# A change to a kernel

A Trainium2 kernel in raw Bass. Each change is traced through the code before it is run; then its result is given, and at the end why.

## The inputs

From the reference program:

~~~python
D_MODEL = 1024
BATCH = 1
SEQ = 512
DEPTH = 2
N_HEADS = 16
N_KV_GROUPS = 2
HEADS_PER_GROUP = N_HEADS // N_KV_GROUPS
HEAD_DIM = 64
N_KV_PARTS = 6
N_BRANCH = 3
L_CMP = 32
STRIDE_CMP = 16
L_SLC = 64
N_SEL = 16
WINDOW = 512
Q_CHUNK = 64
CONV_WIDTH = 31
FFN_HIDDEN = -(-(8 * D_MODEL) // (3 * 256)) * 256
EPS = 1e-6
NEG = -1e30
FORCE = 1e9
CHUNK = 64
N_MEM = 256
A_GROUPS = 4
A_GROUP_DIM = 128
A_WIDTH = A_GROUPS * A_GROUP_DIM
A_BLOCK = 128
FOX_HEADS = 8
FOX_HEAD_DIM = 64
FOX_WIDTH = FOX_HEADS * FOX_HEAD_DIM
Q_BLOCK = 128
POOL_WINDOWS = (2, 4, 8, 16)
POOL_GROUP_DIM = 128
POOL_WIDTH = len(POOL_WINDOWS) * POOL_GROUP_DIM
CONV_WIDTH_2 = 512
CONV_K = 3
MIX_WIDTH = 1024
EVEN_IN = 2 * A_WIDTH + 3 * FOX_WIDTH + FOX_HEADS
ODD_IN = POOL_WIDTH + 3 * CONV_WIDTH_2
XA_HEADS = 4
XA_HEAD_DIM = 128
XA_WIDTH = XA_HEADS * XA_HEAD_DIM
D_FF = -(-(8 * D_MODEL) // (3 * 256)) * 256
N_EVEN = (DEPTH + 1) // 2
N_ODD = DEPTH // 2
_drawn_inputs = setup_inputs
def setup_inputs(seed=0):
    out = dict(first_inputs(seed))
    for name, value in second_inputs(seed + 1).items():
        if name != "x":
            out[name + "_2"] = value
    return out
def setup_inputs(seed=0):
    import zlib
    import numpy as np
    out = dict(_drawn_inputs(seed))
    spreads = {}
    factors = {'a_ln_b': 2.719,
     'cmp_pos_k': 8.0,
     'b_norm': 3.994,
     'g_xa_2': 8.0,
     'g_mem_2': 5.565,
     'xa_gq_2': 8.0,
     'xa_gk_2': 8.0,
     'e_g_qn_2': 6.368,
     'e_g_kn_2': 5.733,
     'o_s_pool_2': 3.029}
    for name, (base, spread) in spreads.items():
        noise = np.random.default_rng([zlib.crc32(name.encode()), seed]).standard_normal(out[name].shape)
        drawn = base * np.exp(spread * noise) if base else spread * noise
        out[name] = __import__('jax').numpy.asarray(drawn.astype(out[name].dtype))
    for name, factor in factors.items():
        out[name] = (out[name] * factor).astype(out[name].dtype)
    return out
~~~

## The kernel

This version passes the check below. Parts that the changes do not touch are left out, as marked.

~~~python
from contextlib import ExitStack
import numpy as np
import concourse.bass as bass
from concourse import mybir
F32 = mybir.dt.float32
FR = mybir.dt.float32r
ALU = mybir.AluOpType
ACT = mybir.ActivationFunctionType
AXX = mybir.AxisListType.X
P = 128
S = 512
NT = S // P
D = 1024
KD = D // P
F = 2816
KF = F // P
# ... lines 17 to 19 left out
XAH = 4
# ... lines 21 to 31 left out
SLOTS = 4
PANEL = 1024
ARENA = 88
RING_BANKS = 4
# ... lines 36 to 50 left out
    def __init__(self, sem):
        self.sem, self.total = sem, 0
# ... lines 53 to 56 left out
def after(eng, signal, value):
    if isinstance(value, int) and value <= 0:
        return
    eng.wait_ge(signal.sem, value)
# ... lines 61 to 74 left out
        self.wh = self.place("wh", [P, SLOTS, PANEL], FR)
        self.wl = self.place("wl", [P, SLOTS, PANEL], FR)
        self.xh_at = self.at
        self.xh = self.place("xh", [P, KD, S], FR)
        self.xl_at = self.at
        self.xl = self.place("xl", [P, KD, S], FR)
# ... lines 81 to 99 left out
        self.psum = ctx.enter_context(nc.psum_tensor("psum", [P, 8, S], F32))
        self.landed = [Signal(ctx.enter_context(nc.semaphore(f"landed{i}"))) for i in range(SLOTS)]
        self.weights_high = self.flag("weights_high")
        self.weights_split = self.flag("weights_split")
        self.panels_used = self.flag("panels_used")
        self.banks_freed = self.flag("banks_freed")
# ... lines 106 to 119 left out
    def flag(self, name):
        if name not in self.flags:
            self.flags[name] = Signal(self.ctx.enter_context(self.nc.semaphore(name)))
        return self.flags[name]
    def col(self, name, i=0):
        return self.cols[:, bass.ds(AT[name] + i, 1)]
# ... lines 126 to 132 left out
        slot = n0 % SLOTS
# ... lines 134 to 136 left out
        slot = n0 % SLOTS
# ... lines 138 to 142 left out
        slot = n0 % SLOTS
# ... lines 144 to 155 left out
def three(nc, out, ah, al, bh, bl, start, stop):
    nc.tensor.matmul(out, ah, bh, start=start, stop=False)
    nc.tensor.matmul(out, ah, bl, start=False, stop=False)
    return nc.tensor.matmul(out, al, bh, start=False, stop=stop)
# ... lines 160 to 164 left out
    def scalar(self, act):
        pass
    def vector(self, dve):
        pass
    def tensor(self, pe):
        pass
class Load(Stage):
    def __init__(self, c):
        self.c = c
        self.cols_in = c.flag("cols_in")
        c.x_in = [c.flag(f"x_in{q}") for q in range(KD // 2)]
        self.eps_set = c.flag("eps_set")
        self.gains_merged = c.flag("gains_merged")
# ... lines 178 to 188 left out
    def scalar(self, act):
        act.sem_inc(self.c.weights_high.sem, SLOTS)
        act.wait_ge(self.cols_in.sem, 16)
        act.wait_ge(self.eps_set.sem, 1)
    def vector(self, dve):
        dve.sem_inc(self.c.weights_split.sem, SLOTS)
        dve.sem_inc(self.c.banks_freed.sem, RING_BANKS)
        dve.wait_ge(self.cols_in.sem, 16)
        cols = self.c.cols
        fn, mix, both = (slice(AT[n], AT[n] + KD) for n in ("final_norm", "g_mix", "fn_mix"))
        dve.tensor_tensor(cols[:, both], cols[:, fn], cols[:, mix], ALU.mult).then_inc(self.gains_merged.sem, 1)
    def tensor(self, pe):
        pe.sem_inc(self.c.panels_used.sem, SLOTS)
class FirstPanels(Stage):
    def __init__(self, c):
        self.c = c
    def scalar(self, act):
        for n in range(SLOTS, 2 * SLOTS):
            self.c.split_high(act, n, 1, n)
        act.wait_ge(self.c.consts.sem, 16 * len(SQUARES))
    def vector(self, dve):
        for n in range(SLOTS, 2 * SLOTS):
            self.c.split_low(dve, n, 1, n)
        dve.wait_ge(self.c.consts.sem, 16 * len(SQUARES))
    def tensor(self, pe):
        pe.wait_ge(self.c.consts.sem, 16 * len(SQUARES))
class Prepare(Stage):
    def __init__(self, c, gain, norm=None):
        self.c, self.gain, self.norm = c, gain, norm
        self.high, self.ready = c.flag("x_high"), c.flag("x_ready")
        self.high0, self.ready0 = self.high.reserve(KD), self.ready.reserve(KD)
# ... lines 220 to 265 left out
class Norm(Stage):
    def __init__(self, c, source, now=False):
        self.c, self.source, self.now, self.step = c, source, now, 0
        c.last_norm = self
        self.stat, self.root, self.done = c.flag("stat"), c.flag("root_s"), c.flag("rstd_s")
        self.spread = c.flag("rstd_spread")
        self.stat0, self.root0, self.done0 = self.stat.reserve(1), self.root.reserve(1), self.done.reserve(2)
        self.spread0 = self.spread.reserve(1)
# ... lines 274 to 287 left out
    def along(self, pe):
# ... lines 289 to 295 left out
    def tensor(self, pe):
        if self.now:
            self.sums(pe)
            self.along(pe)
    def scalar(self, act):
        c = self.c
        act.wait_ge(self.stat.sem, self.stat0 + 1)
        after(act, self.done, self.done0)
        c.nc.scalar.activation(c.root_tok[:], c.psum[:, 5, 0:NT], ACT.Sqrt, bias=c.eps[:]).then_inc(self.root.sem, 1)
    def vector(self, dve):
        c = self.c
        dve.wait_ge(self.root.sem, self.root0 + 1)
        dve.reciprocal(c.rstd_tok[:], c.root_tok[:]).then_inc(self.done.sem, 1)
        dve.wait_ge(self.spread.sem, self.spread0 + 1)
        dve.tensor_copy(c.rstd[:], c.psum[:, 4, :]).then_inc(self.done.sem, 1)
        dve.wait_ge(self.done.sem, self.done0 + 2)
class DoubleNorm(Norm):
    BANK = 7
    def __init__(self, c, source):
        self.c, self.source, self.now, self.step = c, source, False, 0
        c.last_norm = self
        self.stat, self.root, self.done = c.flag("stat"), c.flag("root_s"), c.flag("rstd_s")
        self.spread = c.flag("rstd_spread")
# ... lines 319 to 335 left out
    def along(self, pe):
# ... lines 337 to 339 left out
        for bank, r in ((self.BANK, self.one), (4, c.rstd_tok)):
# ... lines 341 to 344 left out
    def scalar(self, act):
        c = self.c
        act.wait_ge(self.stat.sem, self.stat0 + 1)
        after(act, self.done, self.first)
        c.nc.scalar.activation(c.root_tok[:], c.psum[:, 5, 0:NT], ACT.Sqrt, bias=c.eps[:]).then_inc(self.root.sem, 1)
        act.wait_ge(self.done.sem, self.first + 3)
        c.nc.scalar.activation(c.root_tok[:], self.two, ACT.Sqrt, bias=c.eps[:]).then_inc(self.root.sem, 1)
# ... lines 352 to 369 left out
class Gated(Stage):
    def __init__(self, c, weights, pairs, source, norm, hidden=None, conv=None):
        self.c, self.weights, self.pairs, self.source, self.norm = c, weights, pairs, source, norm
        self.hidden, self.conv, self.taps = hidden, conv, None
        self.panel0, self.product0 = c.take_panels(2 * pairs), c.take_products(2 * pairs)
        self.gated = c.flag("gated")
        self.made = c.flag("made")
        self.high = c.flag("hidden_high")
        self.ready = c.flag("hidden_ready")
# ... lines 379 to 388 left out
    def tensor(self, pe):
        c = self.c
        def four(i):
            for j in range(4):
# ... lines 393 to 396 left out
                slot = n0 % SLOTS
# ... lines 398 to 429 left out
    def vector(self, dve):
# ... lines 431 to 434 left out
        def four(i):
            for r in range(2):
# ... lines 437 to 457 left out
                else:
                    dve.tensor_tensor(c.up[:, r, :], c.up[:, r, :], c.pre[:, r, :], ALU.mult).then_inc(
                        self.made.sem, 1)
# ... lines 461 to 465 left out
class Residual(Stage):
    def __init__(self, c, weights, act_parts, source, cuts, pack, gain, bias=None, last=False, weighted=False):
        self.c, self.weights, self.parts, self.source = c, weights, act_parts, source
        self.weighted = weighted
        self.cuts, self.pack, self.gain, self.bias, self.last = cuts, pack, gain, bias, last
        self.norm = c.last_norm
        self.per = KD * len(cuts) // pack
        self.panel0, self.product0 = c.take_panels(self.per), c.take_products(KD)
        self.body = 4 * pack if len(cuts) == 1 else 4
        self.turns = KD // self.body
        self.body_panels = self.body * len(cuts) // pack
        self.within = c.flag("within_panel")
        self.within0 = self.within.reserve(KD - KD // pack)
        self.high, self.ready = c.flag("x_high"), c.flag("x_ready")
# ... lines 480 to 486 left out
    def sync(self, sp):
        c, w = self.c, self.c.dram[self.weights]
        def turn(i):
# ... lines 490 to 500 left out
        repeat(sp, self.turns, turn, straight=self.last)
    def tensor(self, pe):
        c = self.c
        ah, al = self.parts
        def turn(i):
            for m in range(self.body):
# ... lines 507 to 509 left out
                for q, blocks in enumerate(self.cuts):
                    j = (m * len(self.cuts) + q) // self.pack
                    n0 = self.panel0 + j
                    slot = n0 % SLOTS
                    if m % self.pack == 0:
                        pe.wait_ge(c.weights_split.sem, n0 + self.body_panels * i + 1)
                    for b in range(blocks):
                        k = sum(self.cuts[:q]) + b
                        if m == 0:
                            pe.wait_ge(self.source.ready.sem, self.source.ready0 + k + 1)
# ... lines 520 to 522 left out
                    if m % self.pack == self.pack - 1:
                        mm.then_inc(c.panels_used.sem, 1)
                    else:
                        mm.then_inc(self.within.sem, 1)
        repeat(pe, self.turns, turn, straight=self.last)
    def panels_of(self, m):
        if self.pack > 1:
            return [m // self.pack] if m % self.pack == self.pack - 1 else []
        return [m * len(self.cuts) + q for q in range(len(self.cuts))]
    def gpsimd(self, pool):
# ... lines 533 to 537 left out
        if self.weighted:
            pool.wait_ge(self.source.ready.sem, self.source.ready0 + KF)
            pool.memset(c.pre[:, 0, :], 0.0).then_inc(self.w_summed.sem, 1)
        def turn(i):
# ... lines 542 to 555 left out
        repeat(pool, self.turns, turn, straight=self.weighted)
    def scalar(self, act):
        c = self.c
        def turn(i):
            for m in range(self.body):
                if self.gain:
                    at = bass.ds(self.body * i + m, 1)
                    act.wait_ge(c.banks_freed.sem, self.product0 + m + 1 + self.body * i)
                    c.nc.scalar.activation(c.xh[:, at, :], c.x[:, at, :], ACT.Copy,
                                           scale=c.col(self.gain[0], self.gain[1] + m + self.body * i)).then_inc(
                        self.high.sem, 1)
                if self.weighted:
                    after(act, self.w_summed, m + self.body * i)
                    act.activation(c.up[:, m % 2, :].rearrange("p (a n) -> p a n", a=1), c.x[:, at, :], ACT.Square,
                                   scale=c.col("final_norm", m + self.body * i)).then_inc(self.w_squared.sem, 1)
                for j in self.panels_of(m):
                    c.ahead(c.split_high, act, self.panel0, j, i, self.body_panels)
        if self.weighted:
            act.wait_ge(c.flag("gains_merged").sem, 1)
        repeat(act, self.turns, turn, straight=self.last or self.weighted)
    def vector(self, dve):
        c = self.c
        def turn(i):
            for m in range(self.body):
                at = bass.ds(self.body * i + m, 1)
                last = (m // self.pack * len(self.cuts)) + len(self.cuts)
                if m % self.pack == self.pack - 1:
                    dve.wait_ge(c.panels_used.sem, self.panel0 + last + self.body_panels * i)
                else:
                    dve.wait_ge(self.within.sem, self.within0 + m // self.pack + 1)
                bank = (self.product0 + m) % RING_BANKS
                out = c.psum[:, bank:bank + 1, :]
                if self.bias:
                    dve.scalar_tensor_tensor(c.x[:, at, :], out, c.col(self.bias, m + self.body * i), c.x[:, at, :],
# ... lines 590 to 603 stand in the diff
        self.c, self.source = c, source
        self.out_done = c.flag("out_done")
    def gpsimd(self, pool):
        c = self.c
        for m in range(KD):
            pool.wait_ge(c.banks_freed.sem, self.source.product0 + m + 1)
            pool.dma_start(c.dram["out"][m], c.x[:, m, :]).then_inc(self.out_done.sem, 16)
        pool.wait_ge(self.out_done.sem, 16 * KD)
class Chain:
    def __init__(self, eng, signal):
        self.eng, self.flag = eng, signal
    def link(self, ins):
        ins.then_inc(self.flag.sem, 1)
        self.flag.total += 1
        self.eng.wait_ge(self.flag.sem, self.flag.total)
class Convolution(Stage):
# ... lines 620 to 622 left out
    def __init__(self, c, source):
        self.c, self.source = c, source
# ... lines 625 to 645 left out
        self.high, self.ready = c.flag("conv_high_s"), c.flag("conv_ready")
        self.ready0 = 0
# ... lines 648 to 653 left out
    def some(self, dve, count, turn):
        c = self.c
        for _ in range(count):
# ... lines 657 to 664 left out
            if k == 0 and m == pair[0]:
                dve.wait_ge(self.pads.sem, 1)
                dve.wait_ge(self.source.made.sem, self.source.made0 + pair[1] + 1)
            if k == 0:
                dve.tensor_scalar(out, taps, w, c.col("dw_b", m), ALU.mult, ALU.add).then_inc(self.tapped.sem, 1)
# ... lines 670 to 681 left out
    def split_in_high(self, act, m):
        act.wait_ge(self.pads.sem, 1)
        act.wait_ge(self.source.made.sem, self.source.made0 + m + 1)
# ... lines 685 to 689 left out
    def diagonals(self, act, count):
        c = self.c
        for _ in range(count):
# ... lines 693 to 700 left out
            act.activation(self.diag[:, 2 * at, :], c.sq["ident"][:], ACT.Copy,
                           scale=c.col("dw_w", m * TAPS + k)).then_inc(self.diags.sem, 1)
# ... lines 703 to 705 left out
    def vector(self, dve):
# ... lines 707 to 715 left out
        for k, m in enumerate(self.WHOLE):
            dve.wait_ge(self.pe_tapped.sem, 2 * (TAPS - self.OURS) + (k + 1) * TAPS)
            dve.tensor_scalar(self.out[:, m, :], c.psum[:, 6 + k, :], c.col("dw_b", m), None, ALU.add).then_inc(
# ... lines 719 to 738 left out
    def scalar(self, act):
# ... lines 740 to 752 left out
        for m in range(KD + 1):
            if m < KD:
                act.wait_ge(self.ln_scaled.sem, m + 1)
                act.activation(self.out[:, m, :], self.out[:, m, :], ACT.Silu, bias=c.col("ln_b", m)).then_inc(
# ... lines 757 to 789 left out
class PadZeros(Stage):
    def __init__(self, c, buffer, width, signal):
        self.buffer, self.width, self.done = buffer, width, c.flag(signal)
    def gpsimd(self, pool):
        pool.memset(self.buffer[:, :, 0:self.width], 0.0).then_inc(self.done.sem, 1)
class Project(Stage):
    def __init__(self, c, weights, count, parts, source, norm, dest, scale=None, func=None, pad=0, first=0):
        self.c, self.weights, self.count, self.parts, self.source = c, weights, count, parts, source
        self.norm, self.dest, self.scale, self.func, self.pad, self.first = norm, dest, scale, func, pad, first
        self.panel0, self.product0 = c.take_panels(count), c.take_products(count)
        self.acted = c.flag("acted")
        self.acted0 = self.acted.reserve(count) if func else 0
# ... lines 802 to 808 left out
    def tensor(self, pe):
        c = self.c
        ah, al = self.parts
        def four(i):
            for j in range(4):
                n0, t0 = self.panel0 + j, self.product0 + j
                slot = n0 % SLOTS
                after(pe, c.banks_freed, t0 + 4 * i - (RING_BANKS - 1))
                pe.wait_ge(c.weights_split.sem, n0 + 4 * i + 1)
                for k in range(KD):
                    if j == 0:
                        pe.wait_ge(self.source.ready.sem, self.source.ready0 + k + 1)
# ... lines 821 to 823 left out
                mm.then_inc(c.panels_used.sem, 1)
# ... lines 825 to 839 left out
    def vector(self, dve):
        c = self.c
        dve.wait_ge(self.norm.done.sem, self.norm.done0 + 2)
        def four(i):
            for j in range(4):
                dve.wait_ge(c.panels_used.sem, self.panel0 + j + 1 + 4 * i)
                bank = (self.product0 + j) % RING_BANKS
                d = self.dest[:, bass.ds(4 * i + j, 1), self.pad:self.pad + S]
                r = c.rstd[:].rearrange("p (a n) -> p a n", a=1)
                if self.scale:
                    dve.scalar_tensor_tensor(d, c.psum[:, bank:bank + 1, :], c.col(self.scale, j + 4 * i), r, ALU.mult,
# ... lines 851 to 853 left out
                c.ahead(c.split_low, dve, self.panel0, j, i, 4)
        repeat(dve, self.count // 4, four)
class ProjectTokens(Stage):
    def __init__(self, c, weights, parts, source, dest, tiles_=NT, norm=None, func=None):
        self.c, self.weights, self.parts, self.source = c, weights, parts, source
        self.dest, self.tiles, self.norm, self.func = dest, tiles_, norm, func
        self.panel0, self.product0 = c.take_panels(4), c.take_products(4)
        self.acted = c.flag("acted")
        self.acted0 = self.acted.reserve(tiles_) if func else 0
    def sync(self, sp):
        c, w = self.c, self.c.dram[self.weights]
        for j in range(4):
# ... lines 866 to 887 stand in the diff
            c.ahead(c.split_high, act, self.panel0, j, 0, 4)
        for i in range(self.tiles):
            if self.func:
                act.wait_ge(c.banks_freed.sem, self.product0 + i + 1)
# ... lines 892 to 899 stand in the diff
        for i in range(self.tiles):
            bank = (self.product0 + i) % RING_BANKS
            if self.norm:
                dve.tensor_scalar(self.dest[:, i, :], c.psum[:, bank, :], c.rstd_tok[:, i:i + 1], None,
                                  ALU.mult).then_inc(c.banks_freed.sem, 1)
            else:
                dve.tensor_copy(self.dest[:, i, :], c.psum[:, bank, :]).then_inc(c.banks_freed.sem, 1)
        if self.tiles < RING_BANKS:
            dve.wait_ge(c.banks_freed.sem, self.product0 + self.tiles)
            dve.sem_inc(c.banks_freed.sem, RING_BANKS - self.tiles)
class HeadSquares(Stage):
    def __init__(self, sums):
        self.sums = sums
    def scalar(self, act):
        self.sums.square_all(act)
class HeadSums(Stage):
    def __init__(self, c, name, tiles, heads, width, wait, buffers):
        self.buffers = buffers
        self.c, self.tiles, self.heads, self.width, self.held_until = c, tiles, heads, width, wait
        n, self.nt = len(tiles), width // P
# ... lines 920 to 922 left out
        self.root, self.done = c.flag("hn_root"), c.flag("hn_inverse")
# ... lines 924 to 937 left out
    def square_all(self, act):
        self.held_until(act)
        for t, z in enumerate(self.tiles):
            act.activation(self.buffers[t][:, 0:self.width], z, ACT.Square).then_inc(self.squares.sem, 1)
    def scalar(self, act):
        c = self.c
        act.wait_ge(self.stat.sem, self.t0 + len(self.tiles))
        act.activation(self.r[:], c.psum[:, 7, 0:len(self.tiles) * self.nt * self.heads], ACT.Sqrt,
                       bias=c.eps[:]).then_inc(self.root.sem, 1)
    def vector(self, dve):
        dve.wait_ge(self.root.sem, self.r0 + 1)
        dve.reciprocal(self.r[:], self.r[:]).then_inc(self.done.sem, 1)
class HeadScale(Stage):
    def __init__(self, c, sums, gains):
        self.c, self.sums, self.gains = c, sums, gains
        self.spread, self.done = c.flag("hn_spread"), c.flag("hn_done")
# ... lines 954 to 967 left out
    def tensor(self, pe):
        c, s = self.c, self.sums
        pe.wait_ge(s.done.sem, s.d0 + 1)
        for t in range(len(s.tiles)):
# ... lines 972 to 978 left out
            mm.then_inc(self.spread.sem, 1)
    def vector(self, dve):
        s = self.sums
        for t, z in enumerate(s.tiles):
            dve.wait_ge(self.spread.sem, self.s0 + t + 1)
            dve.scalar_tensor_tensor(z, z, self.gains[t], self.c.psum[:, 5 + t % 2, 0:s.width], ALU.mult,
                                     ALU.mult).then_inc(self.done.sem, 1)
class Split(Stage):
    def __init__(self, c, source, count, parts, first, waits):
        self.c, self.from_, self.count, self.parts, self.first, self.waits = c, source, count, parts, first, waits
        self.turned, self.high = c.flag("o_turned"), c.flag("o_high")
        self.ready = c.flag("o_ready")
        self.t0, self.h0, self.r0 = self.turned.reserve(count), self.high.reserve(count), self.ready.reserve(count)
# ... lines 992 to 1000 left out
    def scalar(self, act):
        c = self.c
        for m in range(self.count):
            act.wait_ge(self.turned.sem, self.t0 + m + 1)
            act.activation(self.parts[0][:, self.first + m, :], c.psum[:, 6 + m % 2, :], ACT.Copy).then_inc(
                self.high.sem, 1)
# ... lines 1007 to 1013 left out
class KeysValues(Stage):
    PARTS = 6
    def __init__(self, c, source, norm):
        self.c, self.source, self.norm = c, source, norm
        self.panel0, self.product0 = c.take_panels(self.PARTS), c.take_products(self.PARTS)
# ... lines 1019 to 1023 left out
        self.high, self.ready = c.flag("xb_high_s"), c.flag("xb_ready")
        self.ready0 = 0
# ... lines 1026 to 1033 left out
    def tensor(self, pe):
        c = self.c
        for j in range(self.PARTS):
            n, t = self.panel0 + j, self.product0 + j
            slot = n % SLOTS
# ... lines 1039 to 1047 left out
    def turn(self, pe):
# ... lines 1049 to 1055 left out
    def keep(self, act, keys):
# ... lines 1057 to 1108 left out
class Compress(Stage):
    HALVES = slice(0, 64), slice(64, 128)
    def __init__(self, c, kv):
# ... lines 1112 to 1174 left out
    def keep(self, dve):
# ... lines 1176 to 1192 left out
class Gates:
    N = 3 * HEADS
    def __init__(self, c, source, comp):
        self.c, self.source, self.comp = c, source, comp
        self.panel0, self.product0 = c.take_panels(1), c.take_products(1)
        c.take_products(3)
        self.gates = c.place("gates", [P, NT, self.N])
        self.done, self.turned, self.kept = c.flag("gates_done"), c.flag("gates_turned"), c.flag("gates_kept")
# ... lines 1201 to 1203 left out
    def product(self, pe):
        c = self.c
        ah, al = self.source.parts
        n, slot = self.panel0, self.panel0 % SLOTS
# ... lines 1208 to 1215 left out
    def turn(self, pe):
# ... lines 1217 to 1237 left out
    def keep(self, dve):
        dve.wait_ge(self.turned.sem, 1)
        dve.tensor_copy(self.gates[:], self.c.psum[:, 5, 0:256].rearrange("p (i n) -> p i n", i=NT)[:, :, 0:self.N]
                        ).then_inc(self.kept.sem, 1)
class CompressedAttention:
    def __init__(self, c, q, kv, comp, gates):
# ... lines 1244 to 1251 left out
        self.chain = c.flag("vector_chain")
# ... lines 1253 to 1275 left out
    def turn(self, pe, quad, bank):
# ... lines 1277 to 1298 left out
    def add(self, dve, g):
        bank = 4 + 2 * g
        dve.wait_ge(self.loaded.sem, 16 * g + 16)
        dve.wait_ge(self.scores.sem, g + 1)
        dve.tensor_tensor(self.t[g][:], self.c.psum[:, bank:bank + 2, :].rearrange("p b (i n) -> p (b i) n", i=2),
                          self.bias[:], ALU.add).then_inc(self.added.sem, 1)
# ... lines 1305 to 1322 left out
class StackedKeys:
    def __init__(self, c, kv, comp):
# ... lines 1325 to 1330 left out
        self.high, self.done = c.flag("k_high"), c.flag("k_stacked")
# ... lines 1332 to 1338 left out
class Queries(Stage):
    def __init__(self, c, kv, comp, gates, keys, norm):
        self.c, self.kv, self.comp, self.gates, self.keys, self.norm = c, kv, comp, gates, keys, norm
        self.panel0, self.product0 = c.take_panels(KD), c.take_products(KD)
# ... lines 1343 to 1345 left out
        self.high, self.done = c.flag("q_high"), c.flag("q_low")
# ... lines 1347 to 1362 left out
        ah, al = self.kv.parts
        n, t = self.panel0 + j, self.product0 + j
        slot = n % SLOTS
# ... lines 1366 to 1441 left out
class BranchAttention(Stage):
# ... lines 1443 to 1446 left out
    def __init__(self, c, queries, keys, kv, comp, gates):
# ... lines 1448 to 1462 left out
        self.ready0 = 0
# ... lines 1464 to 1518 left out
    def turn(self, pe, n):
# ... lines 1520 to 1641 left out
class CausalAttention(Stage):
# ... lines 1643 to 1645 left out
    def __init__(self, c, name, kind, q, tiles_, where, **more):
        self.c, self.kind, self.q, self.tiles, self.more = c, kind, q, tiles_, more
# ... lines 1648 to 1842 left out
class Loads(Stage):
    def __init__(self, c, items, wait, signal):
        self.c, self.items, self.held_until = c, items, wait
        self.done = c.flag(signal)
        self.d0 = self.done.total
        self.done.reserve(16 * len(items))
    def value(self):
        return self.d0 + 16 * len(self.items)
# ... lines 1851 to 1854 left out
class GateNorm(Stage):
    def __init__(self, c, loads, v, v_stage, gain):
        self.c, self.loads, self.v, self.vs, self.gain = c, loads, v, v_stage, gain
        names = ("sg_square", "sg_summed", "sg_root", "sg_ready")
        self.squared, self.summed, self.root, self.normed = [c.flag(n) for n in names]
        self.ms = c.small[:, 0:16]
        self.chain = c.flag("vector_chain")
    def scalar(self, act):
        c = self.c
        for i in range(NT):
            act.wait_ge(self.vs.acted.sem, self.vs.acted0 + i + 1)
            after(act, self.summed, i - 1)
# ... lines 1867 to 1869 left out
    def vector(self, dve):
        c = self.c
        ch = Chain(dve, self.chain)
# ... lines 1873 to 1876 left out
        dve.wait_ge(self.root.sem, 1)
        ch.link(dve.reciprocal(self.ms, self.ms))
        dve.wait_ge(self.loads.done.sem, self.loads.value())
        for i in range(NT):
            for g in range(4):
                v = self.v[:, i, g * P:(g + 1) * P]
                dve.scalar_tensor_tensor(v, v, self.ms[:, 4 * i + g:4 * i + g + 1], self.gain[:, g * P:(g + 1) * P],
                                         ALU.mult, ALU.mult).then_inc(self.normed.sem, 1)
class SpatialGate(Stage):
    def __init__(self, c, loads, u, v, u_stage, gate_norm, w, bias, parts):
        self.c, self.loads, self.u, self.v, self.us, self.normed = c, loads, u, v, u_stage, gate_norm.normed
        self.w, self.bias, self.parts = w, bias, parts
        names = ("sg_masked", "sg_mixed", "sg_made", "sg_high", "sg_split")
        self.masked, self.mixed, self.made, self.high, self.ready = [c.flag(n) for n in names]
        self.chain = c.flag("vector_chain")
    def gpsimd(self, pool):
        pool.wait_ge(self.us.norm.stat.sem, self.us.norm.stat0 + 1)
        pool.wait_ge(self.loads.done.sem, self.loads.value())
        pool.memset(self.w[64:128, :, 0:64], 0.0).then_inc(self.masked.sem, 1)
    def scalar(self, act):
        c = self.c
        for g in range(4):
            act.wait_ge(self.made.sem, g + 1)
            act.activation(self.parts[0][:, g, :], c.up[:, g % 2, :], ACT.Copy).then_inc(self.high.sem, 1)
    def vector(self, dve):
        c = self.c
        ch = Chain(dve, self.chain)
        dve.wait_ge(self.us.acted.sem, self.us.acted0 + 4)
        for g in range(5):
            if g < 4:
# ... lines 1907 to 1913 stand in the diff
                dve.wait_ge(self.high.sem, g)
                dve.tensor_tensor(self.parts[1][:, g - 1, :], c.up[:, (g - 1) % 2, :],
                                  self.parts[0][:, g - 1, :].bitcast(F32), ALU.subtract).then_inc(self.ready.sem, 1)
    def tensor(self, pe):
        c = self.c
# ... lines 1919 to 1927 stand in the diff
    def __init__(self, c, loads, bf, tri, sums, free):
        self.c, self.loads, self.bf, self.tri, self.sums, self.free = c, loads, bf, tri, sums, free
        self.panel0, self.product0 = c.take_panels(1), c.take_products(1)
        c.take_products(3)
        self.own = c.place("own_sums", [P, NT, FOX])
        self.gq = c.place("fox_gain", [P, 1])
        self.z = [c.small[:, 64 + 32 * k:96 + 32 * k] for k in range(4)]
        self.turned = c.flag("lf_turned")
        names = ("lf_z", "lf_abs", "lf_exp", "lf_ln", "lf_done", "lf_sum", "lf_kept")
        (self.zed, self.absed, self.exped, self.lned, self.lf, self.summed, self.kept) = [c.flag(n) for n in names]
        self.chain = c.flag("vector_chain")
    def sync(self, sp):
        self.c.load_panel(sp, self.panel0, None, self.panel0, self.c.dram["e_w_f"], KD * FOX)
    def tensor(self, pe):
        c = self.c
        slot, n = self.panel0 % SLOTS, self.panel0
        pe.wait_ge(c.weights_split.sem, n + 1)
        after(pe, c.banks_freed, self.product0 - (RING_BANKS - 1))
        for k in range(KD):
            w = slice(k * FOX, (k + 1) * FOX)
# ... lines 1948 to 1961 stand in the diff
        act.activation(self.z[1], self.z[1], ACT.Exp, scale=-1.0).then_inc(self.exped.sem, 1)
        act.wait_ge(self.exped.sem, 1)
# ... lines 1964 to 1991 stand in the diff
        for i in range(NT):
            for j in range(i + 1):
# ... lines 1994 to 1999 stand in the diff
            for i in range(NT):
# ... lines 2001 to 2015 stand in the diff
        self.c, self.loads, self.zc, self.project, self.inv, self.pads = c, loads, zc, project, inv, pads
        self.t = [c.arena(f"pool_t{k}", 74 + 2.5 * k, [P, self.W + S]) for k in range(2)]
        self.pooled = c.flag("pooled")
        self.chain = c.flag("vector_chain")
    def gpsimd(self, pool):
        pool.memset(self.t[0][:, 0:self.W], 0.0).then_inc(self.pads.sem, 1)
        pool.memset(self.t[1][:, 0:self.W], 0.0).then_inc(self.pads.sem, 1)
    def vector(self, dve):
        c, W = self.c, self.W
        ch = Chain(dve, self.chain)
        dve.wait_ge(self.pads.sem, 3)
        dve.wait_ge(self.loads.done.sem, self.loads.value())
        dve.wait_ge(c.banks_freed.sem, self.project.product0 + 4)
        for g, w in enumerate(POOLS):
            src, k = self.zc[:, g, :], 0
            for level in range(g + 1):
                dst = self.t[k]
                shift = 1 << level
                ch.link(dve.tensor_tensor(dst[:, W:], src[:, W:], src[:, W - shift:W + S - shift], ALU.add))
                src, k = dst, 1 - k
            mean = self.t[k]
            ch.link(dve.tensor_scalar(mean[:, W:], src[:, W:], 1.0 / w, None, ALU.mult))
# ... lines 2038 to 2041 left out
class ShortTaps(Stage):
    def __init__(self, c, hgg, project, pads):
        self.c, self.hgg, self.project, self.pads = c, hgg, project, pads
        self.xg = c.arena("pool_xg", 65, [P, 4, 2 + S])
        self.chain = c.flag("vector_chain")
    def gpsimd(self, pool):
        pool.memset(self.xg[:, :, 0:2], 0.0).then_inc(self.pads.sem, 1)
    def vector(self, dve):
        c = self.c
        ch = Chain(dve, self.chain)
# ... lines 2052 to 2060 left out
class OddParts(Stage):
    def __init__(self, c, loads, means, hgg, gate, parts, wpool):
        self.c, self.loads, self.means, self.hgg, self.gate = c, loads, means, hgg, gate
        self.parts, self.wpool = parts, wpool
        self.ready, self.high = c.flag("pc_ready"), c.flag("pc_high")
        self.ready0 = 0
        self.mapped, self.made = c.flag("pool_mapped"), c.flag("pc_made")
    def vector(self, dve):
        c = self.c
        dve.wait_ge(c.banks_freed.sem, self.gate.product0 + 4)
        for t in range(4):
            gb = self.hgg[:, 4 + t, :]
            dve.tensor_tensor(gb, self.hgg[:, t, :], gb, ALU.mult).then_inc(self.made.sem, 1)
        dve.wait_ge(self.made.sem, 4)
# ... lines 2075 to 2083 left out
    def scalar(self, act):
# ... lines 2085 to 2089 left out
        for t in range(4):
            act.wait_ge(self.made.sem, t + 1)
            act.activation(self.parts[0][:, 4 + t, :], self.hgg[:, 4 + t, :], ACT.Copy).then_inc(self.high.sem, 1)
    def tensor(self, pe):
        c = self.c
        pe.wait_ge(self.loads.done.sem, self.loads.value())
# ... lines 2096 to 2100 left out
class MemoryLoad(Stage):
    def __init__(self, mem):
        self.mem = mem
    def gpsimd(self, pool):
        self.mem.load(pool)
class Memory(Stage):
    def __init__(self, c, layer, wait, mixer):
# ... lines 2108 to 2120 left out
        self.ready0 = self.s[7]
# ... lines 2122 to 2132 left out
    def tensor(self, pe):
        c = self.c
        pe.wait_ge(self.summed.sem, self.s[2] + KD + 1)
        pe.wait_ge(self.mixer.ready.sem, self.mixer.ready0 + KD)
        pe.matmul(c.psum[:, 6, 0:MEM], c.sq["mean"][:], self.sum[:], start=True, stop=True).then_inc(self.stat.sem, 1)
# ... lines 2138 to 2156 left out
class MemoryKeys(Stage):
    def __init__(self, c, weights, mem, dest):
        self.c, self.weights, self.mem, self.dest = c, weights, mem, dest
        self.panel0, self.product0 = c.take_panels(4), c.take_products(4)
# ... lines 2161 to 2165 left out
    def tensor(self, pe):
        c = self.c
        ah, al = self.mem.parts
# ... lines 2169 to 2178 left out
    def scalar(self, act):
        for j in range(4):
            self.c.ahead(self.c.split_high, act, self.panel0, j, 0, 4)
# ... lines 2182 to 2188 left out
class MemoryAttention(Stage):
    SCALE = 1.0 / float(np.sqrt(P))
    def __init__(self, c, layer, q, keys, values, parts, wait):
# ... lines 2192 to 2203 left out
        self.ready0 = self.b[9]
# ... lines 2205 to 2284 left out
class From:
    def __init__(self, ready, ready0):
        self.ready, self.ready0 = ready, ready0
def plan(c):
    stages = []
    def add(stage):
        stages.append(stage)
        return stage
    def feed_forward(w_in, w_out, source, norm, gain, last=False, weighted=False):
        gated = add(Gated(c, w_in, KF, source, norm, hidden=hidden))
        return add(Residual(c, w_out, hidden, From(gated.ready, gated.ready0), [7, 7, 8], 1, gain, last=last,
                            weighted=weighted))
    def memory_attention(layer, free, w_out, mixer_parts, source):
# ... lines 2298 to 2300 left out
        norm = add(Norm(c, res))
# ... lines 2302 to 2321 left out
        hn = add(HeadScale(c, qsum, [c.col("xa_gq", layer)] * XAH))
        parts = (c.arena(f"xo_high{layer}", 0, [P, XAH, S], FR), c.arena(f"xo_low{layer}", 8, [P, XAH, S], FR))
        def normed(eng):
            eng.wait_ge(hn.done.sem, hn.d0 + XAH)
            eng.wait_ge(c.banks_freed.sem, keys.product0 + XAH + RING_BANKS)
# ... lines 2327 to 2333 left out
    norm = add(Norm(c, start))
# ... lines 2335 to 2340 left out
    norm = add(Norm(c, res))
    res = feed_forward("ffn_in0", "ffn_out0", res, norm, ("kv_norm", 0))
    norm = add(Norm(c, res))
# ... lines 2344 to 2357 left out
    qk, vv = c.arena("fox_qk", 54, [P, 8, S]), c.arena("fox_v", 70, [P, NT, 512])
# ... lines 2359 to 2363 left out
    loads = add(Loads(c, [(ws[:], c.dram["e_w_s"]), (gv[:], c.dram["e_g_v"].to_broadcast([P, 512])),
# ... lines 2365 to 2367 left out
    up = add(Project(c, "e_w_u", 4, (c.xh, c.xl), start, norm, u, func=ACT.Gelu_apprx_tanh))
    vp = add(ProjectTokens(c, "e_w_v", (c.xh, c.xl), start, v, norm=norm, func=ACT.Gelu_apprx_tanh))
    gate_norm = GateNorm(c, loads, v, vp, gv)
    spatial = SpatialGate(c, loads, u, v, up, gate_norm, ws, bs, parts)
    sums = c.arena("sums", 32, [P, FOX, S])
    def sums_free(act):
        act.wait_ge(spatial.ready.sem, 4)
# ... lines 2375 to 2380 stand in the diff
        eng.wait_ge(spatial.ready.sem, 4)
# ... lines 2382 to 2392 stand in the diff
        pe.wait_ge(hn.done.sem, hn.d0 + 8)
        pe.wait_ge(lf.kept.sem, FOX + 1)
        pe.wait_ge(c.banks_freed.sem, vvp.product0 + 4)
    def fox_other(eng):
        eng.wait_ge(hn.done.sem, hn.d0 + 8)
        eng.wait_ge(lf.kept.sem, FOX + 1)
    att = add(CausalAttention(c, "fox", "fox", qk[:, 0:4, :], 4, (borrowed + 8, borrowed + 16, (78, 80, 82, 84)), keys=qk[:, 4:8, :], values=vv,
                              sums=sums, own_sum=lf.own, mask=mask, out=o, wait_tensor=fox_tensor,
# ... lines 2401 to 2414 left out
    loads = add(Loads(c, [(wpool[:], c.dram["o_w_pool"]), (inv[:], c.dram["inverse_counts"])], arena_free1,
# ... lines 2416 to 2459 left out
def tiles(v):
# ... lines 2461 to 2541 left out
def kernel(**inputs):
# ... lines 2543 to 2546 left out
    dram = {n: nc.dram_tensor(n, a.shape, mybir.dt.from_np(a.dtype), kind="ExternalInput").ap()
            for n, a in arrays.items()}
    dram["out"] = nc.dram_tensor("out", [KD, P, S], F32, kind="ExternalOutput").ap()
# ... lines 2550 to 2552 left out
~~~

## The check

Each version is built for the chip and then run in the instruction-level simulator with its race detector on. The run must end, and the outputs must be finite and agree with the reference within bounds. A version can fail by a data race, a semaphore race, a deadlock, NaN or inf, wrong values, a read of memory that it has not written, or a refusal by the build. The simulator fills memory that was never written with NaN and refuses most reads of bytes that still belong to an earlier tile.

## Change 1, to the kernel above

~~~diff
--- before.py
+++ after.py
@@ -590,14 +590,14 @@
                                              ALU.add, ALU.add).then_inc(c.banks_freed.sem, 1)
                 else:
                     dve.tensor_tensor(c.x[:, at, :], out, c.x[:, at, :], ALU.add).then_inc(c.banks_freed.sem, 1)
-                for j in self.panels_of(m):
-                    c.ahead(c.split_low, dve, self.panel0, j, i, self.body_panels)
                 if self.gain:
                     dve.wait_ge(self.high.sem, self.high0 + m + 1 + self.body * i)
                     dve.scalar_tensor_tensor(c.xl[:, at, :], c.x[:, at, :],
                                              c.col(self.gain[0], self.gain[1] + m + self.body * i),
                                              c.xh[:, at, :].bitcast(F32), ALU.mult, ALU.subtract).then_inc(
                         self.ready.sem, 1)
+                for j in self.panels_of(m):
+                    c.ahead(c.split_low, dve, self.panel0, j, i, self.body_panels)
         repeat(dve, self.turns, turn, straight=self.last)
 class Store(Stage):
     def __init__(self, c, source):
@@ -866,22 +866,24 @@
             n = self.panel0 + j
             c.load_panel(sp, n, None, n, w[j], PANEL)
     def tensor(self, pe):
+        after(pe, self.c.banks_freed, self.product0)
+        for j in range(4):
+            self.panel(pe, j)
+    def panel(self, pe, j):
         c = self.c
         ah, al = self.parts
-        after(pe, c.banks_freed, self.product0)
-        for j in range(4):
-            n = self.panel0 + j
-            slot = n % SLOTS
-            pe.wait_ge(c.weights_split.sem, n + 1)
-            for b in range(2):
-                k = 2 * j + b
-                pe.wait_ge(self.source.ready.sem, self.source.ready0 + k + 1)
-                for i in range(self.tiles):
-                    t = slice(i * P, (i + 1) * P)
-                    w = slice(b * 512, (b + 1) * 512)
-                    mm = three(c.nc, c.psum[:, (self.product0 + i) % RING_BANKS, :], ah[:, k, t], al[:, k, t],
-                               c.wh[:, slot, w], c.wl[:, slot, w], k == 0, k == KD - 1)
-            mm.then_inc(c.panels_used.sem, 1)
+        n = self.panel0 + j
+        slot = n % SLOTS
+        pe.wait_ge(c.weights_split.sem, n + 1)
+        for b in range(2):
+            k = 2 * j + b
+            pe.wait_ge(self.source.ready.sem, self.source.ready0 + k + 1)
+            for i in range(self.tiles):
+                t = slice(i * P, (i + 1) * P)
+                w = slice(b * 512, (b + 1) * 512)
+                mm = three(c.nc, c.psum[:, (self.product0 + i) % RING_BANKS, :], ah[:, k, t], al[:, k, t],
+                           c.wh[:, slot, w], c.wl[:, slot, w], k == 0, k == KD - 1)
+        mm.then_inc(c.panels_used.sem, 1)
     def scalar(self, act):
         c = self.c
         for j in range(4):
@@ -892,8 +894,12 @@
                 act.activation(self.dest[:, i, :], self.dest[:, i, :], self.func).then_inc(self.acted.sem, 1)
     def vector(self, dve):
         c = self.c
-        for j in range(4):
+        for j in range(3):
             c.ahead(c.split_low, dve, self.panel0, j, 0, 4)
+        self.results(dve)
+        c.ahead(c.split_low, dve, self.panel0, 3, 0, 4)
+    def results(self, dve):
+        c = self.c
         dve.wait_ge(c.panels_used.sem, self.panel0 + 4)
         if self.norm:
             dve.wait_ge(self.norm.done.sem, self.norm.done0 + 2)
@@ -1907,7 +1913,7 @@
                 dve.wait_ge(self.mixed.sem, g + 1)
                 t = c.pre[:, g % 2, :]
                 ch.link(dve.tensor_tensor(t.rearrange("p (i n) -> p i n", i=NT),
-                                          c.psum[:, 6 + g % 2, :].rearrange("p (i n) -> p i n", i=NT),
+                                          c.psum[:, 4 + g, :].rearrange("p (i n) -> p i n", i=NT),
                                           self.bias[:, g:g + 1, :].to_broadcast([P, NT, P]), ALU.add))
                 dve.tensor_tensor(c.up[:, g % 2, :], t, self.u[:, g, :], ALU.mult).then_inc(self.made.sem, 1)
             if g >= 1:
@@ -1919,9 +1925,8 @@
         pe.wait_ge(self.masked.sem, 1)
         pe.wait_ge(self.normed.sem, 16)
         for g in range(4):
-            after(pe, self.made, g - 1)
             for i in range(NT):
-                mm = pe.matmul(c.psum[:, 6 + g % 2, i * P:(i + 1) * P], self.v[:, i, g * P:(g + 1) * P],
+                mm = pe.matmul(c.psum[:, 4 + g, i * P:(i + 1) * P], self.v[:, i, g * P:(g + 1) * P],
                                self.w[:, g, :], start=True, stop=True, skip_group_check=True)
             mm.then_inc(self.mixed.sem, 1)
 class LogForget(Stage):
@@ -1948,14 +1953,17 @@
             mm = three(c.nc, c.psum[0:FOX, self.product0 % RING_BANKS, :], c.wh[:, slot, w], c.wl[:, slot, w],
                        c.xh[:, k, :], c.xl[:, k, :], k == 0, k == KD - 1)
         mm.then_inc(c.panels_used.sem, 1)
+    def turn(self, pe):
+        c = self.c
         pe.wait_ge(c.banks_freed.sem, self.product0 + 1)
         for i in range(NT):
             mm = pe.transpose(c.psum[:, 5, i * FOX:(i + 1) * FOX], c.up[0:FOX, 0, i * P:(i + 1) * P],
                               c.sq["ident"][0:FOX, 0:FOX])
         mm.then_inc(self.turned.sem, 1)
     def scalar(self, act):
-        c = self.c
-        c.ahead(c.split_high, act, self.panel0, 0, 0, 1)
+        self.c.ahead(self.c.split_high, act, self.panel0, 0, 0, 1)
+    def logs(self, act):
+        c = self.c
         act.wait_ge(self.zed.sem, NT)
         act.activation(self.z[1], self.z[0], ACT.Abs).then_inc(self.absed.sem, 1)
         act.wait_ge(self.absed.sem, 1)
@@ -1964,28 +1972,39 @@
         act.activation(self.z[1], self.z[1], ACT.Ln, bias=c.sq["ones"][:, 0:1]).then_inc(self.lned.sem, 1)
     def vector(self, dve):
         c = self.c
-        ch = Chain(dve, self.chain)
         bank = self.product0 % RING_BANKS
-        c.ahead(c.split_low, dve, self.panel0, 0, 0, 1)
-        dve.wait_ge(self.loads.done.sem, self.loads.value())
         dve.wait_ge(c.panels_used.sem, self.panel0 + 1)
         dve.tensor_copy(c.up[0:FOX, 0, :], c.psum[0:FOX, bank, :]).then_inc(c.banks_freed.sem, 1)
+        dve.wait_ge(c.banks_freed.sem, self.product0 + 1)
+        dve.sem_inc(c.banks_freed.sem, 3)
+        c.ahead(c.split_low, dve, self.panel0, 0, 0, 1)
+    def forget(self, dve):
+        c = self.c
+        ch = Chain(dve, self.chain)
+        dve.wait_ge(self.loads.done.sem, self.loads.value())
         dve.wait_ge(self.turned.sem, 1)
         for i in range(NT):
             t = slice(i * FOX, (i + 1) * FOX)
             dve.scalar_tensor_tensor(self.z[0][:, t], c.psum[:, 5, t], c.rstd_tok[:, i:i + 1], self.bf[:],
                                      ALU.mult, ALU.add).then_inc(self.zed.sem, 1)
         dve.wait_ge(self.zed.sem, NT)
-        dve.wait_ge(c.banks_freed.sem, self.product0 + 1)
-        dve.sem_inc(c.banks_freed.sem, 3)
         ch.link(dve.tensor_scalar(self.gq[:], c.col("e_gq"), 1.0 / 8, None, ALU.mult))
         ch.link(dve.tensor_scalar(self.z[2], self.z[0], 0.0, None, ALU.min))
         dve.wait_ge(self.lned.sem, 1)
         dve.tensor_tensor(self.z[3], self.z[2], self.z[1], ALU.subtract).then_inc(self.lf.sem, 1)
-class ForgetSums(Stage):
+class ForgetLogs(Stage):
+    def __init__(self, lf):
+        self.lf = lf
+    def tensor(self, pe):
+        self.lf.turn(pe)
+    def scalar(self, act):
+        self.lf.logs(act)
+    def vector(self, dve):
+        self.lf.forget(dve)
+class ForgetSums:
     def __init__(self, c, lf):
         self.c, self.lf = c, lf
-    def tensor(self, pe):
+    def along(self, pe):
         c, s = self.c, self.lf
         lf, tri = s.z[3].rearrange("p (i h) -> p i h", i=NT), s.tri
         pe.wait_ge(s.lf.sem, 1)
@@ -1994,6 +2013,8 @@
                 mm = pe.matmul(c.psum[:, 6, i * FOX:(i + 1) * FOX], tri[:, 0:P] if j == i else tri[:, P:2 * P],
                                lf[:, j, :], start=(j == 0), stop=(j == i), skip_group_check=True)
         mm.then_inc(s.summed.sem, 1)
+    def spread(self, pe):
+        c, s = self.c, self.lf
         pe.wait_ge(s.kept.sem, 1)
         for h in range(FOX):
             after(pe, s.kept, h if h >= 2 else 0)
@@ -2001,15 +2022,51 @@
                 mm = pe.matmul(c.psum[:, 4 + h % 2, i * P:(i + 1) * P], s.own[:, i, h:h + 1].to_broadcast([P, P]),
                                c.sq["ident"][:], start=True, stop=True, skip_group_check=True)
             mm.then_inc(s.summed.sem, 1)
-    def scalar(self, act):
+    def keep(self, act):
         c, s = self.c, self.lf
         act.wait_ge(s.summed.sem, 1)
         act.activation(s.own[:], c.psum[:, 6, 0:NT * FOX].rearrange("p (i h) -> p i h", i=NT), ACT.Copy).then_inc(
             s.kept.sem, 1)
+    def copies(self, act):
+        c, s = self.c, self.lf
         s.free(act)
         for h in range(FOX):
             act.wait_ge(s.summed.sem, h + 2)
             act.activation(s.sums[:, h, :], c.psum[:, 4 + h % 2, :], ACT.Copy).then_inc(s.kept.sem, 1)
+class FoxValues(ProjectTokens):
+    def __init__(self, c, weights, source, dest, norm, head_sums, forget_sums, head_scale):
+        super().__init__(c, weights, (c.xh, c.xl), source, dest, norm=norm)
+        self.head_sums, self.forget_sums, self.head_scale = head_sums, forget_sums, head_scale
+    def tensor(self, pe):
+        after(pe, self.c.banks_freed, self.product0)
+        self.panel(pe, 0)
+        self.panel(pe, 1)
+        self.forget_sums.along(pe)
+        self.head_sums.tensor(pe)
+        self.panel(pe, 2)
+        self.forget_sums.spread(pe)
+        self.panel(pe, 3)
+        self.head_scale.tensor(pe)
+    def scalar(self, act):
+        c = self.c
+        self.head_sums.square_all(act)
+        for j in range(2):
+            c.ahead(c.split_high, act, self.panel0, j, 0, 4)
+        self.forget_sums.keep(act)
+        self.head_sums.scalar(act)
+        c.ahead(c.split_high, act, self.panel0, 2, 0, 4)
+        self.forget_sums.copies(act)
+        c.ahead(c.split_high, act, self.panel0, 3, 0, 4)
+        self.head_scale.scalar(act)
+    def vector(self, dve):
+        c = self.c
+        for j in range(2):
+            c.ahead(c.split_low, dve, self.panel0, j, 0, 4)
+        self.head_sums.vector(dve)
+        c.ahead(c.split_low, dve, self.panel0, 2, 0, 4)
+        self.results(dve)
+        c.ahead(c.split_low, dve, self.panel0, 3, 0, 4)
+        self.head_scale.vector(dve)
 class PoolMeans(Stage):
     W = 16
     def __init__(self, c, loads, zc, project, inv, pads):
@@ -2375,6 +2432,7 @@
     lf = add(LogForget(c, loads, bf, tri, sums, sums_free))
     add(gate_norm)
     qkp = add(Project(c, "e_w_qk", 8, (c.xh, c.xl), start, norm, qk))
+    add(ForgetLogs(lf))
     add(spatial)
     def qk_done(eng):
         eng.wait_ge(c.banks_freed.sem, qkp.product0 + 8)
@@ -2382,11 +2440,8 @@
     rows = [c.pre[:, 0, :], c.pre[:, 1, :], c.up[:, 0, :], c.up[:, 1, :], c.square[:, 0, :], c.square[:, 1, :],
             c.ssq[:], c.rstd[:]]
     qk_sums = HeadSums(c, "fox_rms", [qk[:, t, :] for t in range(8)], 2, S, qk_done, rows)
-    add(HeadSquares(qk_sums))
-    vvp = add(ProjectTokens(c, "e_w_vv", (c.xh, c.xl), start, vv, norm=norm))
-    add(qk_sums)
-    add(ForgetSums(c, lf))
-    hn = add(HeadScale(c, qk_sums, [lf.gq[:] if t < 4 else c.col("e_gk") for t in range(8)]))
+    hn = HeadScale(c, qk_sums, [lf.gq[:] if t < 4 else c.col("e_gk") for t in range(8)])
+    vvp = add(FoxValues(c, "e_w_vv", start, vv, norm, qk_sums, ForgetSums(c, lf), hn))
     o = c.place("fox_o", [P, NT, 512], offset=c.xh_at)
     borrowed = (c.xh_at - c.arena0) / 1024
     def fox_tensor(pe):
~~~

### Trace

1. The hunks, in order.
 - Residual.vector: the `split_low` ahead calls move behind the `xl` write. Touches `weights_split`, `high`, `ready`.
 - ProjectTokens.tensor: body moved into `panel(pe, j)`, same banks and slots.
 - ProjectTokens.vector: three ahead calls, `results`, then the fourth. Touches `banks_freed`, `weights_split`.
 - SpatialGate.vector: reads bank `4 + g` instead of `6 + g % 2`.
 - SpatialGate.tensor: writes bank `4 + g`; `after(pe, self.made, g - 1)` is removed.
 - LogForget: transposes go to `turn`, logs to `logs`, and the vector tail to `forget`. Touches `c.up[0:FOX, 0, :]`, bank 5, `turned`, `zed`, `banks_freed`.
 - ForgetLogs is new; ForgetSums is cut into `along`, `spread`, `keep`, `copies` on banks 6, 4 and 5.
 - FoxValues interleaves the panels with the head sums, forget sums and head scale.
 - plan: ForgetLogs follows `qkp` and precedes `spatial`; FoxValues replaces five stages.

2. Residual. Can the later split deadlock? The DVE now waits `high0 + m + 1` before splitting. ACT issues that copy before its own `split_high` for the same m, and it waits only for `banks_freed` at `product0 + m + 1`, which the DVE incremented just above. At m = 0 and m = 7 the chain is DVE add, ACT copy, DVE subtract, split. No PE product is needed inside that chain, so it closes.

3. ProjectTokens. The split of ahead panel j = 3 now follows the four result reads. `results` waits `panels_used` at `panel0 + 4`, which PE reaches from this stage's own panels, split earlier by the previous stage's ahead calls. `vp` has four panels and SLOTS is 4, so the ahead calls feed later stages. ACT has issued all four high splits before its activations, so no cycle forms.

4. LogForget vector. The row copy into `c.up[0:FOX, 0, :]` increments `banks_freed`; the DVE waits for `product0 + 1`, then adds 3, giving `product0 + 4` for the four reserved products. The total agrees with `take_products(1)` plus `take_products(3)`.
 Does anything overwrite `c.up` before `turn`? SpatialGate's DVE write of `c.up[:, 0, :]` follows `forget` on the DVE, which waits `turned` at 1, and that increment rides on the last transpose. GateNorm's ACT square destination is in left-out lines and is not judged.

5. Bank 5 after `turn`. PE order is the qkp products, `turn`, then SpatialGate. `turn` writes `c.psum[:, 5, i * FOX:(i + 1) * FOX]`, columns 0:32 over i = 0..3, and increments `turned`. The DVE then runs `dve.wait_ge(self.turned.sem, 1)` and four operations reading `c.psum[:, 5, t]`, each incrementing `zed`, up to 4.
 PE goes on with `pe.wait_ge(self.masked.sem, 1)` and `pe.wait_ge(self.normed.sem, 16)`. At g = 0 it writes bank 4. At g = 1 it writes bank 5, i = 0 covering columns 0:128, with `start=True`.
 Question: does any wait put those g = 1 writes behind the DVE reads of columns 0:32?

6. The two waits. `masked` comes from the Pool, after `norm.stat` and the loads; neither depends on `zed`. `normed` reaches 16 in GateNorm.vector, which the DVE issues before qkp's eight results, hence before `forget`. Both can be satisfied while the DVE still waits for `turned`. The removed `after(pe, self.made, g - 1)` would only have acted from g = 2. `zed` is waited on by ACT and the DVE alone. All lines of SpatialGate.tensor are printed, so no hidden wait stands there.
 Before the change spatial used banks 6 and 7, so bank 5 was untouched. Now the DVE read of bank 5 and the PE write of bank 5 are unordered. They share partitions 0:128 and columns 0:32, so this is both a byte overlap and a same-bank access by two engines. The Trainium skill's PSUM page says such an access is not arbitrated and raises a collision. Only g = 0's four matmuls separate the transposes from that write, while the DVE needs a semaphore arrival and four operations.

7. Bank 4 at g = 0: the last earlier reader is the Norm copy into `c.rstd`. The DVE does it before the qkp results, and `turn` waits for `banks_freed` at `lf.product0 + 1`, an increment that comes later on the DVE than `self.done0 + 2`. Closed. Bank 7 at g = 3 has no newer reader among the printed stages.

8. Bank 6: SpatialGate g = 2 is read by the DVE. FoxValues.tensor waits `banks_freed` at `product0`, met by the qkp results that precede `forget`. Panels 0 and 1 need splits from qkp's ahead calls, also before spatial. `along` then waits `s.lf` at 1, incremented at the end of `forget`, before spatial's DVE work, and writes bank 6 columns 0:32. No wait on `made` at 3 intervenes; `spatial.ready` is only required by `square_all`, whose effect on PE comes at `head_sums.tensor`, after `along`. So bank 6 is a second unordered pair, though two full panels lie between.

9. The rest of FoxValues. `spread` waits `kept` at 1, from ACT `keep`, which waits `summed` at 1 from `along`. ACT's ahead for j = 2 precedes `copies` and needs at most panel 2, already issued by PE. `copies` answers `summed` 2 to 9 with `kept` 2 to 9. Then panel 3, the DVE results and `head_scale` follow. No cycle appears. `spread` starts after the head sums, hence after spatial finished with banks 4 and 5.

10. Weighing. Counts and cross-engine waits settle, and no deadlock shows. The bank 5 conflict of step 6 is unordered on every schedule and comes first; the bank 6 pair is of the same kind and later. The forecast is a data race between PE's g = 1 spatial matmuls and the DVE's reads of the transposed forget logits in PSUM bank 5.

Verdict before the run: it fails with a data race (chance of passing: 7 in 100).

### Result

The version failed with a data race.

~~~text
PsumBankConflict: PSUM bank conflict (core 0): DVE READ(psum) and the earlier PE WRITE(psum) both use PSUM bank 5, partitions 0-31, and nothing orders them: the earlier instruction is PE instruction #5992 and engine DVE is only synchronized with PE instructions through #5984.
Prior Instruction I-13821 :  PE Matmult out=[dt.float32@psum_set+2944:[[4096, 128], [1, 128]]] in=[dt.float32@w_s_129_set+128:[[512, 128], [1, 128]], dt.float32@v_128_set+1664:[[2048, 128], [1, 128]]] start_tensor_calc=True stop_tensor_calc=True tile_size=(128, 128) tile_position=(0, 0)  update:S[sg_mixed]++1
Current Instruction I-7521 : DVE TensorScalarPtr wait:S[lf_turned]>=1 out=[dt.float32@small_65_set+64:[[256, 128], [1, 8]]] in=[dt.float32@psum_set+2560:[[4096, 128], [1, 8]], dt.float32@rstd_tok_67_set:[[4, 128], [1, 1]], dt.float32@b_f_135_set:[[8, 128], [1, 8]]] op0=AluOpType.mult reverse0=False op1=AluOpType.add reverse1=False apply_transpose=False is_tensor_scalar_addr=False is_scalar_tensor_tensor=True is_tensor_tensor_scan=False negate_second_output=False  update:S[lf_z]++1
~~~

## Trying a fix

Steps 5 and 6 found it: DVE I-7521, waiting only for lf_turned, reads bank 5 while PE I-13821 (#5992), the last g = 1 SpatialGate matmul, may write it; DVE knows PE through #5984. PE needs lf_z at 4. Step 8's bank 6 pair needs sg_made at 3.

~~~diff
--- before.py
+++ after.py
@@ -1926,4 +1926,6 @@
         pe.wait_ge(self.normed.sem, 16)
         for g in range(4):
+            if g == 1:
+                pe.wait_ge(c.flag("lf_z").sem, NT)
             for i in range(NT):
                 mm = pe.matmul(c.psum[:, 4 + g, i * P:(i + 1) * P], self.v[:, i, g * P:(g + 1) * P],
@@ -2009,4 +2011,5 @@
         lf, tri = s.z[3].rearrange("p (i h) -> p i h", i=NT), s.tri
         pe.wait_ge(s.lf.sem, 1)
+        pe.wait_ge(c.flag("sg_made").sem, 3)
         for i in range(NT):
             for j in range(i + 1):
@@ -2047,4 +2050,5 @@
         self.forget_sums.spread(pe)
         self.panel(pe, 3)
+        pe.wait_ge(self.forget_sums.lf.kept.sem, FOX + 1)
         self.head_scale.tensor(pe)
     def scalar(self, act):
~~~

The fourth lf_z increment follows all bank 5 reads and needs only turn, already issued. The third sg_made follows the bank 6 read and needs no later PE work. A wait for kept at 9 also puts HeadScale behind ACT's last bank 5 copy, whose spread is already issued. No count changes and no cycle appears. The remaining risk is a hidden conflict in left-out lines, such as the placement of bf or GateNorm's square buffer. Chance of passing: 76 in 100.

The patched version passed the check.

The pass confirms that the version with all three waits runs cleanly; it was not run on a chip. The patch cures the fault and keeps the change. "needs only turn" is false: `forget` also waits for `self.loads.done`. No run tested a wait alone, and whether the one on `kept` is needed rests on left-out lines of `HeadScale`.

## Why change 1 failed

The deciding rule is in the message and in the Trainium skill's PSUM page: two engines on one bank and quadrant must be ordered. By that page, overlapping accesses on a chip raise `PSUM_COLLISION` and colliding reads mostly return wrong data. Before the change the DVE read the logits ahead of `GateNorm`, so the wait for `normed` at 16 covered them, and spatial stayed on banks 6 and 7.

The trace in hindsight. The forecast was right. Steps 5 and 6 decided it. The reported write is the last matmul, i = 3, of the g = 1 group, and shares the bank but no bytes with the reported read; the trace followed i = 0, which covers the columns that are read. Both writes lie in the same unordered group.

One clause of step 8 is false: `spatial.ready` is required not only by `square_all` but also by `sums_free`, which `copies` calls. ACT runs `copies` after `square_all`, so the step's conclusion stands.

Step 8's second pair is unordered in the printed code, although the result does not report it. Before the change, the head sums preceded `ForgetSums` on PE. They wait for squares that follow `spatial.ready`, by step 8's reading of left-out lines. The change moved `along` ahead of them. The patched version orders the pair again with the wait for `sg_made` at 3.

Steps 8 and 9 place the head sums after spatial through left-out lines of `HeadSums`. Steps 2, 3, 8 and 9 lean on the left-out body of `ahead`. The patched version's pass supports the interleaving that it kept, within the simulator.

To carry over. When a change spreads matmul groups over more PSUM banks or moves a stage next to them, list the accesses of every other engine to each new bank, reads and writes, before and after the moved work. For each one in the same 32-partition quadrants, find the chain of waits that orders it with the matmuls.
